# A change to a kernel

A Trainium2 kernel in raw Bass. Each change is traced through the code before it is run; then its result is given, and at the end why.

## The inputs

From the reference program:

~~~python
D_MODEL = 1024
BATCH = 1
SEQ = 1024
DEPTH = 1
DEC_BATCH = 8
DEC_SEQ = 1
PAST_LEN = 8192
PAGE_SIZE = 128
CHUNK = 128
A_WIDTH = D_MODEL
A_HEADS = 8
A_HEAD_DIM = A_WIDTH // A_HEADS
B_WIDTH = D_MODEL
B_GROUPS = 8
CONV_W = 3
FFN_HIDDEN = ((8 * D_MODEL // 3 + 255) // 256) * 256
EPS = 1e-6
IN_COLS = 2 * A_WIDTH + 3 * B_WIDTH + 2 * D_MODEL
SPLITS = (A_WIDTH, 2 * A_WIDTH, 2 * A_WIDTH + B_WIDTH, 2 * A_WIDTH + 2 * B_WIDTH,
          2 * A_WIDTH + 3 * B_WIDTH, 2 * A_WIDTH + 3 * B_WIDTH + D_MODEL)
kernel_name = "hybrid_sgu_shortconv_decoder_step"
_drawn_inputs = setup_inputs
def setup_inputs(seed: int = 0) -> dict:
    key = jax.random.key(seed)
    ks = jax.random.split(key, 24)
    f32 = jnp.float32
    nrm = lambda k, shape, s: (jax.random.normal(k, shape, f32) * s)
    gain = lambda k, shape: (1.0 + 0.05 * jax.random.normal(k, shape, f32))
    return {
        "x_prompt": nrm(ks[0], (BATCH, SEQ, D_MODEL), 1.0),
        "x_sample": nrm(ks[1], (DEC_BATCH, DEC_SEQ, D_MODEL), 1.0),
        "state_conv": nrm(ks[2], (DEPTH, DEC_BATCH, CONV_W - 1, B_WIDTH), 0.5),
        "mix_pre_g": gain(ks[3], (DEPTH, D_MODEL)),
        "mix_post_g": gain(ks[4], (DEPTH, D_MODEL)),
        "w_in": nrm(ks[5], (DEPTH, D_MODEL, IN_COLS), D_MODEL ** -0.5),
        "sgu_ln_g": gain(ks[6], (DEPTH, A_WIDTH)),
        "sgu_ln_b": nrm(ks[7], (DEPTH, A_WIDTH), 0.02),
        "w_s": nrm(ks[8], (DEPTH, A_HEADS, CHUNK, CHUNK), CHUNK ** -0.5),
        "b_s": 1.0 + nrm(ks[9], (DEPTH, A_HEADS, CHUNK), 0.1),
        "conv_w": nrm(ks[10], (DEPTH, CONV_W, B_WIDTH), CONV_W ** -0.5),
        "w_a_out": nrm(ks[11], (DEPTH, A_WIDTH, D_MODEL), A_WIDTH ** -0.5),
        "w_b_out": nrm(ks[12], (DEPTH, B_WIDTH, D_MODEL), B_WIDTH ** -0.5),
        "w_o": nrm(ks[13], (DEPTH, D_MODEL, D_MODEL), D_MODEL ** -0.5),
        "ffn_pre_g": gain(ks[14], (DEPTH, D_MODEL)),
        "ffn_post_g": gain(ks[15], (DEPTH, D_MODEL)),
        "w_gate": nrm(ks[16], (DEPTH, D_MODEL, FFN_HIDDEN), D_MODEL ** -0.5),
        "w_up": nrm(ks[17], (DEPTH, D_MODEL, FFN_HIDDEN), D_MODEL ** -0.5),
        "w_down": nrm(ks[18], (DEPTH, FFN_HIDDEN, D_MODEL), FFN_HIDDEN ** -0.5),
    }
def setup_inputs(seed=0):
    import zlib
    import numpy as np
    out = dict(_drawn_inputs(seed))
    spreads = {}
    factors = {'sgu_ln_b': 2.875}
    for name, (base, spread) in spreads.items():
        noise = np.random.default_rng([zlib.crc32(name.encode()), seed]).standard_normal(out[name].shape)
        drawn = base * np.exp(spread * noise) if base else spread * noise
        out[name] = __import__('jax').numpy.asarray(drawn.astype(out[name].dtype))
    for name, factor in factors.items():
        out[name] = (out[name] * factor).astype(out[name].dtype)
    return out
~~~

## The kernel

This version passes the check below. Parts that the changes do not touch are left out, as marked.

~~~python
from contextlib import ExitStack
import numpy as np
import concourse.bass as bass
from concourse import mybir
D = 1024
SEQ = 1024
NS = 8
KT = D // 128
FFN = 2816
EPS = 1e-6
CS = 258
CP = 260
TOK = 4 * CS
MP = KT // 2
J = FFN // 256
COL_U, COL_V, COL_B, COL_C, COL_X, COL_RA, COL_RB = (i * D for i in range(7))
X, Y, Z, W = 0, 1, 2, 3
PBANK = [Z, W, Y, X, Z, Y, X]
PLAIN_BANK = [Z, W, Y, X]
SLOT_A = [7, 5, 6, 0, 4, 1, 2, 3]
# ... lines 21 to 31 stand in the diff
FIRST_HALF_EVEN = (0, 2, 1, 3)
QORDER = {0: (1, 0, 3, 2), 1: (0, 1, 2, 3), B_A: FIRST_HALF_EVEN}
QORDER.update({b: (1, 3, 0, 2) for b in range(B_B, B_F + 2)})
QORDER.update({b: FIRST_HALF_EVEN for b in (B_D, B_D + MP, B_D + 2 * MP)})
both, only = slice(0, 2), (slice(0, 1), slice(1, 2))
RUNS = [(b, both) for b in range(B_F)]
RUNS += [(B_F, only[0]), (B_UP0, only[0]), (B_F, only[1]), (B_UP0, only[1])]
RUNS += [(b, both) for b in range(B_F + 2, B_END - 1)]
RUNS += [(B_END - 1, only[0]), (B_END - 1, only[1])]
R_LAST = len(RUNS) - 2
BASE, FIRST_RUN, LAST_RUN, SIDX = [0], {}, {}, []
for r, (b, _) in enumerate(RUNS):
    BASE.append(BASE[-1] + (4 if b in QORDER else 7))
    FIRST_RUN.setdefault(b, r)
    LAST_RUN[b] = r
    SIDX.append((SIDX[-1] if SIDX else 0) + (b not in QORDER))
BY_ACT = (0, 1, B_F, B_D)
PL_ACT, PL_DVE = [0], [0]
for b, _ in RUNS:
    PL_ACT.append(PL_ACT[-1] + 4 * (b in QORDER and b in BY_ACT))
    PL_DVE.append(PL_DVE[-1] + 4 * (b in QORDER and b not in BY_ACT))
HI_AT, SUM_BASE = [0], [0]
for b in range(B_END):
    HI_AT.append(HI_AT[-1] + (4 if b in QORDER else 7))
    SUM_BASE.append(SUM_BASE[-1] + (0 if b in QORDER else 4))
STAGE = [RAW_SLOT[b] + 1 if b in RAW_SLOT else b % 2 for b in range(B_END)]
LOADS = [STAGE[:b + 1].count(STAGE[b]) for b in range(B_END)]
def done(run, i):
    return BASE[run] + i + 1
def used(b, pos):
    run = LAST_RUN[b]
    if b not in QORDER:
        return done(run, pos)
    return done(run, max(i for i, n in enumerate(QORDER[b]) if n // 2 == pos // 2))
def places(b):
    if b == B_UP0:
        return [3, 4, 5, 6]
    return [0, 1, 2, 3] if b in QORDER else list(range(7)) if B_UP0 < b < B_D else TURNED
def freed(b, pos):
    place = places(b)[pos]
    if b == B_F + 2:
        return used(B_UP0, place - 3) if place >= 3 else done(FIRST_RUN[B_F], 0)
    if b - 1 in QORDER and place >= 4:
        return BASE[FIRST_RUN[b - 1]]
    return used(b - 1, places(b - 1).index(place))
def lo_at(b, pos):
    return HI_AT[b] + 1 + (pos if b in QORDER else LO_ORDER.index(pos))
def kps(b):
    n = max(b - B_D, 0) // MP
    return K_FIRST[n + 1] - K_FIRST[n] if b >= B_D else MP
def ht_set(j):
    return (1, 0)[j] if j < 2 else j
def slots_of(b):
# ... lines 85 to 91 stand in the diff
O_LOADS = [0, 2, 1, 3, 4, 5, 6, 7]
O_TILES = [2, 3, 8, 0, 1, 6, 7, 4, 5]
O_BANK = [4, 2, 0] * 3
O_SLOT = {1: 5, 3: 7, 5: 4, 7: 6}
# ... lines 96 to 98 left out
def build(nc, x_prompt, x_sample, state_conv, mix_pre_g, mix_post_g, w_in, sgu_ln_g, sgu_ln_b, w_s,
# ... lines 100 to 103 left out
    MUL, ADD, SUB = ALU.mult, ALU.add, ALU.subtract
    AX = mybir.AxisListType.X
    x1_dram = nc.dram_tensor("x1_dram", [9, 128, D], f32, kind="Internal").ap()
    ob_dram = nc.dram_tensor("ob_dram", [4, 128, 2, MP, CS], f32, kind="Internal").ap()
    ra_dram = nc.dram_tensor("ra_dram", [MP, 128, 4, 2, CS], f32, kind="Internal").ap()
    rb_dram = nc.dram_tensor("rb_dram", [MP, 128, 4, 2, CS], f32, kind="Internal").ap()
# ... lines 110 to 112 left out
    with ctx:
# ... lines 114 to 131 left out
        tp_f = [at(f"tp_f{s}", tp_at + s * slot_bytes, [128, 2, 2, MP, CP]) for s in range(8)]
        wv_hi_t = at("wv_hi_t", tp_at + slot_bytes, [128, KT, D], f32r)
        wv_lo_t = at("wv_lo_t", tp_at + slot_bytes + KT * D * 4, [128, KT, D], f32r)
# ... lines 135 to 137 left out
        gv = at("gv", g_at, [128, KT, D])
        mix_s = at("mix_s", g_at + KT * D * 4, [128, KT, NS])
# ... lines 140 to 146 left out
        res = [at(f"res{n}", stage_at[1] + 4096 * n, [128, D]) for n in range(2)]
# ... lines 148 to 150 left out
        x1n_rows = at("x1n_rows", sb_at, [128, D])
# ... lines 152 to 186 left out
        def slot_f(s, part, gs=both, kp=slice(0, MP)):
            return tp_f[s][:, part, gs, kp, 0:CS]
# ... lines 189 to 192 left out
        def quarter(n, k_odd, m_odd):
            return stage[n][:, k_odd::2, 128 * m_odd:128 * m_odd + 128]
        def piece(s, part, gg):
            return tp_f[s][:, part, gg].rearrange("p k c -> p (k c)")[:, 0:D]
# ... lines 197 to 205 left out
        x1_late = [at(f"x1_late{n}", stage_at[0] + n * 4096, [128, D]) for n in range(2)]
# ... lines 207 to 231 left out
        stage_r = at("stage_r", stage_at[0], [128, 2, D], f32r)
        stage_f = at("stage_f", stage_at[0], [128, 2, D])
# ... lines 234 to 236 left out
        for m, s in O_SLOT.items():
            w_o_hi[m], w_o_lo[m], w_o_raw[m] = (t.rearrange("p k c -> p (k c)")[:, 0:D]
                                                for t in (tp[:, s, 0, 1], tp[:, s, 1, 1], tp_f[s][:, 1, 1]))
# ... lines 240 to 246 left out
        def raw_part(b, pos, kp=MP):
            n = STAGE[b]
            k_odd, m_odd = divmod(pos, 2)[::-1] if b in QORDER else {0: (0, 0), 2: (1, 0), 6: (1, 1)}[pos]
            if b in RAW_SLOT:
                return raw_home(b, k_odd)[:, :, 128 * m_odd:128 * m_odd + 128]
            return stage[n][:, k_odd:2 * kp:2, 128 * m_odd:128 * m_odd + 128]
        def raw_home(b, k_odd):
            return tp_f[RAW_SLOT[b]][:, k_odd, 1].rearrange("p k c -> p (k c)")[:, 0:D].rearrange("p (k c) -> p k c", c=256)
        FIRST_SQUARES = (0, 2)
        def squares_before(e):
            return sum(n not in FIRST_SQUARES for n in range(e))
        def y_event(e):
            if e < 4:
                return divmod(QORDER[B_D + 2 * MP][e], 2) + (both,)
            a, b = ((0, 0), (1, 1), (0, 1), (1, 0))[e % 4]
# ... lines 262 to 280 left out
        raw_in = {b: sem(f"raw_in{b}") for b in RAW_SLOT}
# ... lines 282 to 297 left out
        gate_ready = sem("gate_ready")
        q_saved = [sem(f"q_saved{n}") for n in range(4)]
# ... lines 300 to 303 left out
        o_full, o_sq, o_scaled, o_packed = sem("o_full"), sem("o_sq"), sem("o_scaled"), sem("o_packed")
# ... lines 305 to 319 left out
        def _(pe):
# ... lines 321 to 499 left out
            def o_part(i, j, k):
# ... lines 501 to 513 left out
                if j == KT - 1:
                    ins.then_inc(o_full, 1)
# ... lines 516 to 609 left out
            for n, u in enumerate(Y_ORDER):
# ... lines 611 to 619 left out
        def _(sp):
# ... lines 621 to 626 left out
            def wv_load(k):
                sp.dma_start(gv[:, k, :], w_in[0, 128 * k:128 * k + 128, COL_V:COL_V + D]).then_inc(wv_in[k], 16)
            def columns(weights, col, k0=0, n=KT):
                return weights[128 * k0:128 * k0 + 128 * n, col:col + 256].rearrange("(k p) c -> p k c", p=128)
            def load(b):
                if b < B_C:
                    src = columns(w_in[0], COL_U + 256 * b)
                elif b < B_RA:
                    src = columns(w_in[0], (COL_C, COL_X, COL_B)[(b - B_C) % 3] + 256 * ((b - B_C) // 3))
                elif b < B_A:
                    src = columns(w_in[0], (COL_RA, COL_RB)[(b - B_RA) // MP] + 256 * (b % MP))
                elif b < B_F:
                    src = columns((w_a_out, w_b_out)[(b - B_A) // MP][0], 256 * (b % MP))
                elif b < B_D:
                    src = columns((w_gate, w_up)[(b - B_F) % 2][0], 256 * ((b - B_F) // 2))
                else:
                    src = columns(w_down[0], 256 * ((b - B_D) % MP), 2 * K_FIRST[(b - B_D) // MP], 2 * kps(b))
                if b in RAW_SLOT:
                    sp.wait_ge(o_full, 7)
                    for a in range(2):
                        sp.dma_start(raw_home(b, a), src[:, a::2]).then_inc(raw_in[b], 16)
                    return
                if b == B_F + 2:
                    sp.wait_ge(o_full, 9)
                elif b == B_F + 3:
                    sp.wait_ge(x1n_ready, 9)
                    sp.wait_ge(x1_saved, 16 * 9)
                elif b >= 2:
                    last = max(n for n in range(b) if STAGE[n] == STAGE[b])
                    sp.wait_ge(w_lo, HI_AT[last + 1])
                sp.dma_start(stage[STAGE[b]][:, 0:2 * kps(b), :], src).then_inc(stage_in[STAGE[b]], 16)
            x_load(0)
            wv_load(0)
            sp.dma_start(pre_gain[:, :], mix_pre_g[0:1, :].to_broadcast((128, D))).then_inc(pre_in, 16)
# ... lines 661 to 666 left out
            sp.dma_start(ln_g[0:NS, :], sgu_ln_g[0:1, :].to_broadcast((NS, D))).then_inc(ln_in, 16)
            sp.dma_start(ln_b[:, :], sgu_ln_b[0:1, :].to_broadcast((128, D))).then_inc(ln_in, 16)
# ... lines 669 to 674 left out
            sp.dma_start(mix_b[:, :, :].rearrange("p h i -> p (h i)"),
                         b_s[0:1].rearrange("a h i -> a (h i)").to_broadcast((128, D))).then_inc(mix_in, 16)
# ... lines 677 to 682 left out
            load(0)
# ... lines 684 to 688 left out
            load(1)
            load(2)
            for b in range(1, B_C + 1):
                load(b + 2)
            SPILL = (0, 3, 1, 2)
            for b in range(B_C + 1, B_RA):
                mp, kind = (b - B_C) // 3, (b - B_C) % 3
                if kind == 2:
                    for i, n in enumerate(SPILL):
                        sp.wait_ge(b_ready, 4 * mp + i + 1)
                        sp.dma_start(ob_dram[n, :, :, mp, :], q[:, n]).then_inc(q_saved[n], 16)
                load(b + 2)
            for b in range(B_RA, B_A):
                spill = (ra_dram, rb_dram)[(b - B_RA) // MP]
                for i, n in enumerate(SPILL):
                    sp.wait_ge(gate_ready, 4 * (b - B_RA) + i + 1)
                    sp.dma_start(spill[b % MP, :, n], q[:, n]).then_inc(q_saved[n], 16)
                load(b + 2)
            def ob_load(n):
                sp.wait_ge(q_saved[n], 16 * MP)
                sp.dma_start(slot_f(4 + n, 1), ob_dram[n]).then_inc(t_in[n], 16)
            def gate_load(b):
                for i, n in enumerate(SPILL if B_A + 1 < b <= B_B else QORDER[max(b - 1, B_A)]):
                    if b == B_A:
                        sp.wait_ge(q_saved[n], 16 * 3 * MP)
                    elif b - 1 in QORDER:
                        sp.wait_ge(pl_dve, PL_DVE[b - 1] + i + 1)
                    else:
                        sp.wait_ge(a_gated, 4 * (b - 2 - B_A) + i + 1)
                    sp.dma_start(q[:, n], (ra_dram, rb_dram)[(b - B_A) // MP][b % MP, :, n]).then_inc(gate_in[n], 16)
            gate_load(B_A)
            for b in range(B_A, B_F):
                if b == B_A + 1:
                    sp.wait_ge(prod_done, BASE[B_A + 1])
                    ob_load(1)
                if b + 2 < B_F:
                    load(b + 2)
                if b == B_B - 1:
                    for i, n in enumerate((3, 0, 2)):
                        sp.wait_ge(prod_done, done(b, i))
                        ob_load(n)
                if b + 1 < B_F:
                    gate_load(b + 1)
            def o_load(m):
                if m == 0:
                    sp.wait_ge(w_lo, HI_AT[B_F - 1])
                elif m != 2:
                    sp.wait_ge(prod_done, done(B_F - 1, {1: 1, 3: 1, 4: 2, 5: 3, 6: 3, 7: 3}[m]))
# ... lines 737 to 751 left out
            sp.dma_start(pre2_gain, ffn_pre_g[0:1, :].to_broadcast((128, D)).rearrange("p (n c) -> p n c", n=2)).then_inc(pre2_in, 16)
            for m in O_LOADS:
                o_load(m)
            res_load(0)
            res_load(1)
            sp.wait_ge(pl_dve, PL_DVE[B_F])
            sp.dma_start(post_gain, mix_post_g[0:1, :].to_broadcast((128, D)).rearrange("p (n c) -> p n c", n=4)).then_inc(post_in, 16)
            for i in range(7):
                x1_save(i)
                res_load(i + 2)
            load(B_F)
            load(B_UP0)
            x1_save(7)
            load(B_F + 2)
            x1_save(8)
            load(B_F + 3)
            for i, n in enumerate(QORDER[B_UP0]):
                sp.wait_ge(pl_dve, PL_DVE[LAST_RUN[B_UP0]] + i + 1)
                sp.dma_start(hid_dram[n, 0, :, :, 0, :], q[:, n]).then_inc(hid_saved[n], 16)
            def spill_hidden(j, i):
                n = SPILL[i]
# ... lines 773 to 775 left out
            def spill_totals(j):
                k = max(k for k in range(3) if K_FIRST[k] <= j)
                for i, t in enumerate(HT_ORDER):
# ... lines 779 to 788 left out
            def total_load(n, t, free):
                sp.wait_ge(ht_saved[t], 16 * K_FIRST[n + 1])
                operand_load(n, ht_dram[t, n], total_in[t], t, free)
            EARLY = (B_D - 5, B_D + 1, B_D + MP + 1)
            for b in range(B_F + 2, B_END):
                last = b + 1 in (B_D, B_D + MP, B_D + 2 * MP)
                if b + 2 < B_END and not last:
                    load(b + 2)
                r, j, n = LAST_RUN[b], (b - B_F) // 2, (b + 1 - B_D) // MP
                spills = b < B_D and (b - B_F) % 2
                if last:
                    t_load(n, 0, done(r, 0))
                    total_load(n, 0, done(r, 1))
                    t_load(n, 2, done(r, 2))
                if spills:
                    spill_hidden(j, 0)
                if last:
                    total_load(n, 1, done(r, 3))
                    total_load(n, 2, done(r, 4))
                    load(b + 2)
                if spills:
                    spill_hidden(j, 1)
                if last:
                    t_load(n, 3, done(r, 5))
                if spills:
                    spill_hidden(j, 2)
                if last:
                    total_load(n, 3, done(r, 6))
                if spills:
                    spill_hidden(j, 3)
                    spill_totals(j)
                if b == B_F + 3:
                    sp.wait_ge(ft_sum, 4)
                    sp.wait_ge(f_lo, 8)
# ... lines 823 to 826 left out
                if b in EARLY:
                    n = EARLY.index(b)
                    t_load(n, 1, BASE[LAST_RUN[(B_UP0, B_D, B_D + MP)[n]] + 1])
# ... lines 830 to 847 left out
            sp.wait_ge(prod_done, done(LAST_RUN[B_D + 2 * MP], 3))
# ... lines 849 to 851 left out
            sp.wait_ge(w_lo, HI_AT[B_END - 1])
            x1_load(4)
            x1_load(5)
            sp.wait_ge(prod_done, done(R_LAST, 2))
            x1_load(6)
            x1_load(7)
            sp.wait_ge(prod_done, done(R_LAST, 5))
            x1_load(SAMPLES)
            for n, u in enumerate(Y_ORDER[:-1]):
                y_store(n, u, slice(0, D))
            y_store(8, 7, slice(0, 512))
            y_store(8, 7, slice(512, D))
# ... lines 864 to 868 left out
        def _(pool):
# ... lines 870 to 875 left out
            for part, (smp, ready) in enumerate(((smp_hi, xn_hi_done), (smp_lo, xn_lo_done))):
# ... lines 877 to 885 left out
            def rest(b, p):
                kp = kps(b)
                hi, lo = w_ring(b, p, kp)
                pool.wait_ge(w_hi, HI_AT[b] + p + 1)
                if b in QORDER or p in (0, 2, 6):
                    src = raw_part(b, p, kp)
                else:
                    src = ring(ring_f, b, p, kp)
                    pool.wait_ge(s_sum, SUM_BASE[b] + {1: 2, 3: 4, 4: 3, 5: 4}[p])
                pool.tensor_tensor(lo, src, hi.bitcast(f32), SUB).then_inc(w_lo, 1)
            def prepare(b):
                for p in range(4) if b in QORDER else LO_ORDER:
                    rest(b, p)
            for b in range(B_F):
                prepare(b)
            for i, m in enumerate(O_LOADS):
                pool.wait_ge(o_hi, i + 1)
                pool.tensor_tensor(w_o_lo[m], w_o_raw[m], w_o_hi[m].bitcast(f32), SUB).then_inc(o_lo, 1)
            for part, (smp, ready) in enumerate(((smp_hi, h_hi), (smp_lo, h_lo))):
# ... lines 905 to 910 left out
            prepare(B_UP0)
            def sum_square(e):
                if e not in FIRST_SQUARES:
                    m, b, gs = y_event(e)
                    n = squares_before(e)
                    pool.wait_ge(y_sq, e + 1)
                    if n:
                        pool.wait_ge(y_added, n)
                    total = ysum(b)[:, gs]
                    pool.tensor_tensor(total, total, ysq(n % 2)[:, gs], ADD).then_inc(y_added, 1)
            for b in range(B_F + 2, B_END):
                if b > B_D + 2 * MP:
                    e = 4 * (b - 1 - B_D - 2 * MP)
                    rest(b, 0)
                    rest(b, 2)
                    rest(b, 1)
                    sum_square(e)
                    rest(b, 4)
                    sum_square(e + 1)
                    rest(b, 3)
                    rest(b, 5)
                    sum_square(e + 2)
                    rest(b, 6)
                    sum_square(e + 3)
                else:
                    prepare(b)
            for e in range(12, 20):
                sum_square(e)
# ... lines 939 to 943 left out
            for v in range(0, 18, 3):
# ... lines 945 to 949 left out
                pool.tensor_tensor(y, y, y_tmp[v // 3 % 2][0:rows, :], ADD).then_inc(y_pool, 1)
# ... lines 951 to 954 left out
        def total_rows(n, gg):
            return tp_f[SLOT_A[4 + n]][:, 1, gg, :, 0:256].rearrange("p k (h d) -> p k h d", h=2)
        def total_samples(n):
            return tp_f[SLOT_A[4 + n]][:, 1, :, :, 256:CS]
# ... lines 959 to 969 left out
        H_STEPS = [(mp, n) for mp in range(MP) for n in QORDER[B_B]]
        @block.scalar
        def _(act):
# ... lines 973 to 990 left out
            def hi(b, p):
                kp = kps(b)
                if b in RAW_SLOT:
                    act.wait_ge(raw_in[b], 32)
                    src = raw_part(b, p, kp)
                elif b in QORDER or p in (0, 2, 6):
                    act.wait_ge(stage_in[STAGE[b]], 16 * LOADS[b])
# ... lines 998 to 1001 left out
                if b == B_UP0:
                    act.wait_ge(o_full, 9)
# ... lines 1004 to 1008 left out
            def prepare(b, first=0, last=7):
                for p in range(first, min(last, 4 if b in QORDER else 7)):
                    hi(b, p)
            def s1(r):
                gs = RUNS[r][1]
                act.wait_ge(prod_done, done(r, 0))
# ... lines 1015 to 1048 left out
            def u_plain(r, i, bank):
                act.wait_ge(prod_done, done(r, i))
# ... lines 1051 to 1085 left out
            for r in range(B_C, B_RA):
                s1(r)
                prepare(r + 1)
            def a_split(n):
# ... lines 1090 to 1092 left out
                else:
                    act.wait_ge(prod_done, done(B_A - 1, {0: 0, 2: 2, 3: 5}[n]))
# ... lines 1095 to 1097 left out
            def gate(n, ready, r):
                act.wait_ge(ready, SIDX[r])
                act.activation(q[:, n], q[:, n], ACT.Sigmoid).then_inc(gate_ready, 1)
# ... lines 1101 to 1105 left out
            for r in range(B_RA, B_A):
                last = r == B_A - 1
# ... lines 1108 to 1126 left out
                if r == B_RA + 1:
# ... lines 1128 to 1139 left out
                else:
                    prepare(r + 1, 6)
                gate(2, c21_done, r)
            def b_split(n):
                act.wait_ge(t_in[n], 16)
                act.activation(slot(4 + n, 0), slot_f(4 + n, 1), ACT.Copy).then_inc(b_hi, 1)
            at_split(3)
            prepare(B_A + 1, 0, 2)
            at_split(2)
            prepare(B_A + 1, 2)
            for r in range(B_A + 1, B_B):
                s1(r)
                if r < B_B - 1:
                    prepare(r + 1, 0, 5)
                    if r == B_A + 1:
                        b_split(1)
                    prepare(r + 1, 5)
# ... lines 1157 to 1163 left out
            def h_split(mp, i):
                n = QORDER[B_B][i]
                act.wait_ge(h_ready, 4 * mp + i + 1)
                act.wait_ge(prod_done, BASE[B_B])
# ... lines 1168 to 1171 left out
            for mp in range(MP):
                b = B_B + mp
# ... lines 1174 to 1193 left out
            def o_square(i):
                rows = rows_of(O_TILES[i])
                act.wait_ge(o_full, i + 1)
# ... lines 1197 to 1203 left out
            def x1n_keep(i):
# ... lines 1205 to 1212 left out
                else:
# ... lines 1214 to 1217 left out
                    else:
                        for n, bank in enumerate((first, second)):
                            ins = act.activation(dst[:, 4 * n:4 * n + 4], ps[:, bank, :].rearrange("p (k c) -> p k c", c=128), ACT.Copy)
                ins.then_inc(x1n_kept, 1)
            def f_split(c):
                b, gg = O_CHUNKS[c]
                act.wait_ge(x1n_kept, (3, 5, 7, 9)[c])
                if gg:
                    act.wait_ge(o_full, 9)
                for a in range(2):
                    act.activation(tp[:, 4 + 2 * a + b, 0, gg, :, 0:CS], x1n_part(a, b, gg), ACT.Copy).then_inc(f_hi, 1)
            def silu_plain(r, i):
                n, gs = QORDER[B_F][i], RUNS[r][1]
                act.wait_ge(prod_done, done(r, i))
# ... lines 1232 to 1250 left out
            x1_square(4)
            x1n_keep(3)
            o_square(5)
            x1_square(5)
            x1n_keep(4)
            o_square(6)
            f_split(1)
            x1_square(6)
            x1n_keep(5)
            o_square(7)
            prepare(B_F, 0, 2)
            x1_square(7)
            prepare(B_F, 2)
            x1n_keep(6)
            r = FIRST_RUN[B_F]
            o_square(8)
            x1n_keep(7)
            prepare(B_UP0, 0, 3)
            f_split(2)
            x1_square(8)
# ... lines 1271 to 1274 left out
            prepare(B_UP0, 3)
# ... lines 1276 to 1291 left out
            def t_split(n, s):
                ks = slice(0, kps(B_D + MP * n))
                if s < 4:
                    act.wait_ge(total_in[s], 32 * (n + 1))
                else:
                    act.wait_ge(t_in[s - 4], 16 + 32 * (n + 1))
                act.activation(slot(s, 0, both, ks), slot_f(s, 1, both, ks), ACT.Copy).then_inc(t_hi, 1)
            def t_begin(n, r, nb):
                s1(r)
                t_split(n, 4)
                prepare(nb, 0, 1)
                t_split(n, 0)
                prepare(nb, 1, 2)
                t_split(n, 6)
                prepare(nb, 2)
            for j in range(1, J):
                b = B_F + 2 * j
                r = FIRST_RUN[b]
                if j == J - 1:
                    t_split(0, 5)
                s1(r)
# ... lines 1313 to 1341 left out
            def down_copy(r, i):
                n = QORDER[B_D][i]
                act.wait_ge(prod_done, done(r, i))
# ... lines 1345 to 1347 left out
            for b in range(B_D, B_END - 1):
                r, (kb, mp) = FIRST_RUN[b], divmod(b - B_D, MP)
                if mp == 0:
                    for i, s in enumerate((7, 1, 2, 3)):
                        t_split(kb, s)
# ... lines 1353 to 1374 left out
                else:
                    s1(r)
                    prepare(b + 1)
                    if mp == MP - 2:
                        t_split(kb + 1, 5)
# ... lines 1380 to 1408 left out
        def _(dve):
            links = [0]
            def link(ins):
                links[0] += 1
                ins.then_inc(chain, 1)
                dve.wait_ge(chain, links[0])
            def rsqrt(y, a, t):
                link(dve.tensor_scalar(y.bitcast(i32), a.bitcast(i32), -0.5, float(0x5F3759DF), MUL, ADD))
                for _ in range(3):
                    link(dve.tensor_tensor(t, y, y, MUL))
                    link(dve.scalar_tensor_tensor(t, t, -0.5, a, MUL, MUL))
                    link(dve.scalar_tensor_tensor(y, t, 1.5, y, ADD, MUL))
            def scale_rows(i):
                rows = rows_of(V_TILES[i])
                a, y, w = (small[0:rows, 20 + n:21 + n] for n in range(3))
                dve.wait_ge(sumsq, i + 1)
                link(dve.tensor_scalar(a, small[0:rows, i:i + 1], 1.0 / D, EPS, MUL, ADD))
                rsqrt(y, a, w)
                dve.wait_ge(pre_in, 16)
                dve.scalar_tensor_tensor(x_norm[i % 2][0:rows, :], x_rows[i % 2][0:rows, :], y, pre_gain[0:rows, :], MUL, MUL).then_inc(x_scaled, 1)
# ... lines 1429 to 1438 left out
            def v_layer_norm(i):
# ... lines 1440 to 1443 left out
                link(dve.bn_stats(small[0:rows, 30:36], v[:, 512:1024]))
                link(dve.bn_aggr(small[0:rows, 36:38], small[0:rows, 24:36]))
                a, y, w = (small[0:rows, 40 + n:41 + n] for n in range(3))
                link(dve.tensor_scalar(a, small[0:rows, 37:38], EPS, None, ADD))
                rsqrt(y, a, w)
                dve.tensor_scalar(v, v, small[0:rows, 36:37], y, SUB, MUL).then_inc(v_norm, 1)
# ... lines 1450 to 1459 left out
            for i in range(9):
# ... lines 1461 to 1466 left out
                if i == 0:
                    dve.wait_ge(v_norm, 1)
                    dve.wait_ge(ln_in, 32)
                    link(dve.tensor_tensor(v_smp[0:NS, :], v_smp[0:NS, :], ln_g[0:NS, :], MUL))
                    dve.tensor_tensor(v_smp[0:NS, :], v_smp[0:NS, :], ln_b[0:NS, :], ADD).then_inc(vs_ready, 1)
                if i == 7:
# ... lines 1473 to 1476 left out
                    link(dve.tensor_tensor(mix_s[:, :, :], ps[:, 5, 0:NS * KT].rearrange("p (k b) -> p k b", k=KT),
                                           ws00[:, :].unsqueeze(2).to_broadcast((128, KT, NS)), MUL))
                    dve.tensor_tensor(mix_s[:, :, :], mix_s[:, :, :], mix_b[:, :, 0:1].to_broadcast((128, KT, NS)), ADD).then_inc(const_copied, 1)
            def tx_total(n):
                x_q0, x_q1, x_q2, x_q3, t1, t2, t3, t4 = SLOT_A
                q1, q3 = slot_f(t3, 1), slot_f(t3, 0)
                if n == 0:
                    dve.tensor_tensor(q1, slot_v(x_q1, 0), slot_v(x_q1, 1), ADD)
                    link(dve.tensor_tensor(q3, slot_v(x_q3, 0), slot_v(x_q3, 1), ADD))
                    link(dve.tensor_tensor(slot_f(t1, 1), q1, slot_v(x_q0, 0), SUB))
                    ins = dve.tensor_tensor(slot_f(t1, 1), slot_f(t1, 1), slot_v(x_q0, 1), SUB)
                elif n == 1:
                    dve.wait_ge(tx_sum, 1)
                    ins = dve.tensor_tensor(slot_f(t2, 1), q3, slot_f(t1, 1), SUB)
                elif n == 2:
                    ins = dve.tensor_tensor(slot_f(t3, 1), q3, q1, SUB)
                else:
                    dve.wait_ge(tx_sum, 2)
                    link(dve.tensor_tensor(slot_f(t4, 1), slot_v(x_q2, 0), slot_f(t2, 1), SUB))
                    ins = dve.tensor_tensor(slot_f(t4, 1), slot_f(t4, 1), slot_v(x_q2, 1), ADD)
                ins.then_inc(tx_sum, 1)
            def tx_rest(n):
                dve.wait_ge(tx_hi, n + 1)
                s = SLOT_A[4 + n]
                dve.tensor_tensor(slot(s, 1), slot_f(s, 1), slot_v(s, 0), SUB).then_inc(tx_lo, 1)
            def sums(b, i):
                if b in QORDER:
                    return
                kp, p = kps(b), (1, 3, 4, 5)[i]
                dve.wait_ge(prod_done, freed(b, p))
                dve.wait_ge(stage_in[STAGE[b]], 16 * LOADS[b])
                a11, a12, a21, a22 = (quarter(STAGE[b], k_odd, m_odd)[:, 0:kp] for k_odd, m_odd in ((0, 0), (1, 0), (0, 1), (1, 1)))
                out = ring(ring_f, b, p, kp)
                if i == 0:
                    ins = dve.tensor_tensor(out, a21, a22, ADD)
                elif i == 1:
                    dve.wait_ge(s_sum, SUM_BASE[b] + 1)
                    ins = dve.tensor_tensor(out, ring(ring_f, b, 1, kp), a11, SUB)
                elif i == 2:
                    ins = dve.tensor_tensor(out, a11, a21, SUB)
                else:
                    dve.wait_ge(s_sum, SUM_BASE[b] + 2)
                    ins = dve.tensor_tensor(out, a12, ring(ring_f, b, 3, kp), SUB)
                ins.then_inc(s_sum, 1)
            def c11(r, dst):
                gs = RUNS[r][1]
                dve.wait_ge(prod_done, done(r, 2))
                dve.wait_ge(s1_done, SIDX[r])
                dve.tensor_tensor(dst, reg(Y, gs), s_a[:, gs], ADD).then_inc(c11_done, 1)
            def u1(r):
                gs = RUNS[r][1]
                dve.wait_ge(prod_done, done(r, 3))
                dve.wait_ge(c11_done, SIDX[r])
                dve.tensor_tensor(s_a[:, gs], reg(X, gs), s_a[:, gs], ADD).then_inc(u1_done, 1)
            def u3(r, dst):
                gs = RUNS[r][1]
                dve.wait_ge(u1_done, SIDX[r])
                dve.tensor_tensor(dst, reg(W, gs), s_a[:, gs], ADD).then_inc(u3_done, 1)
            def u2(r):
                gs = RUNS[r][1]
                dve.wait_ge(prod_done, done(r, 4))
                dve.wait_ge(u3_done, SIDX[r])
                dve.tensor_tensor(s_a[:, gs], reg(Z, gs), s_a[:, gs], ADD).then_inc(u2_done, 1)
            def c22(r, dst):
                gs = RUNS[r][1]
                dve.wait_ge(u2_done, SIDX[r])
                dve.tensor_tensor(dst, reg(W, gs), s_a[:, gs], ADD).then_inc(c22_done, 1)
            def c12(r, dst):
                gs = RUNS[r][1]
                dve.wait_ge(u3_done, SIDX[r])
                dve.wait_ge(prod_done, done(r, 5))
                dve.tensor_tensor(dst, reg(Y, gs), dst, ADD).then_inc(c12_done, 1)
            def c21(r, dst):
                gs = RUNS[r][1]
                dve.wait_ge(prod_done, done(r, 6))
                dve.tensor_tensor(dst, reg(X, gs), s_a[:, gs], ADD).then_inc(c21_done, 1)
            def mix_evict(m, r):
                heads = gv[:, :, 128 * m:128 * m + 128]
                dve.wait_ge(mixed, m + 1)
                dve.scalar_tensor_tensor(heads, bank_pair(2 * r), par[:, P_LN + m:P_LN + m + 1],
                                         mix_b[:, m:m + 1, :].to_broadcast((128, 8, 128)), MUL, ADD).then_inc(mix_out, 1)
            def u_product(m, b, src):
                smp = mix_s[:, m].rearrange("p (g b i) -> p b g i", g=2, b=2)[:, b]
                dve.wait_ge(mix_out, m + 1)
                dve.tensor_tensor(smp, smp, src[:, :, 256:CS], MUL)
                for gg in range(2):
                    heads = gv[:, 4 * gg + 2 * b:4 * gg + 2 * b + 2, 128 * m:128 * m + 128]
                    ins = dve.tensor_tensor(heads, heads, src[:, gg, 0:256].rearrange("p (h d) -> p h d", h=2), MUL)
                ins.then_inc(u_prod, 1)
            def u_plain(r, i):
                n = QORDER[r][i]
# ... lines 1568 to 1573 left out
            dve.tensor_tensor(mix_b[:, :, :], mix_b[:, :, :], bank_pair(4), ADD).then_inc(bias_ready, 1)
# ... lines 1575 to 1581 left out
            mix_evict(1, Y)
            mix_evict(2, X)
            u_plain(0, 2)
            tx_rest(0)
            u_plain(0, 3)
            mix_evict(3, X)
            tx_total(3)
            u_plain(1, 0)
            mix_evict(4, Z)
            sums(2, 0)
            u_plain(1, 1)
            sums(2, 1)
            sums(2, 2)
            tx_rest(1)
            u_plain(1, 2)
            mix_evict(5, W)
            sums(2, 3)
            tx_rest(2)
            u_plain(1, 3)
            tx_rest(3)
            for r in range(2, B_C):
                at_r = 4 * (r - 2)
                sums(r + 1, 0)
                dve.wait_ge(u_prod, 4 * r)
                c11(r, q[:, 0])
                u1(r)
# ... lines 1608 to 1628 left out
            def middle(r, nb, dst):
                u1(r)
                u3(r, dst)
                sums(nb, 1)
                u2(r)
            def c_run(r, mp):
                sums(r + 1, 0)
                for n in range(4):
                    if mp:
                        dve.wait_ge(q_saved[n], 16 * mp)
# ... lines 1639 to 1645 left out
            def cx_product(m, a, b, x, n):
                smp = tail[:, 2:2 + NS, m].rearrange("p (g b i) -> p b g i", g=2, b=2)[:, b]
                rows = c_in[:, a, 2:2 + SEQ].rearrange("p (g b t) -> p b g t", g=2, b=2)[:, b]
                dve.tensor_tensor(smp, x[:, :, 256:CS], q[:, n, :, 256:CS], MUL)
                return dve.tensor_tensor(rows, x[:, :, 0:256], q[:, n, :, 0:256], MUL)
            def conv(mp, a, taps):
# ... lines 1652 to 1658 left out
                for k in taps:
                    tap = par[:, P_CONV + KT * k + m:P_CONV + KT * k + m + 1]
                    rows = c_in[:, a, k:k + SEQ].rearrange("p (g b t) -> p g b t", g=2, b=2)
                    if k:
                        dve.wait_ge(conv_step, 3 * m + k)
                        for gg in range(2):
                            dve.scalar_tensor_tensor(out_s[:, gg], smp[k][:, gg], tap, out_s[:, gg], MUL, ADD)
                            ins = dve.scalar_tensor_tensor(out[:, gg], rows[:, gg], tap, out[:, gg], MUL, ADD)
# ... lines 1667 to 1693 left out
            def b_run(r, mp):
# ... lines 1695 to 1699 left out
                dve.tensor_tensor(q[:, 0], s_b[:, :], q[:, 0], MUL).then_inc(b_ready, 1)
# ... lines 1701 to 1711 left out
                dve.tensor_tensor(q[:, 3], s_b[:, :], q[:, 3], MUL).then_inc(b_ready, 1)
# ... lines 1713 to 1715 left out
                dve.tensor_tensor(q[:, 1], s_c[:, :], q[:, 1], MUL).then_inc(b_ready, 1)
# ... lines 1717 to 1719 left out
                dve.tensor_tensor(q[:, 2], s_b[:, :], q[:, 2], MUL).then_inc(b_ready, 1)
# ... lines 1721 to 1734 left out
            def at_total(n):
                dve.wait_ge(prod_done, done(B_A - 1, (1, 3, 4, 6)[n]))
# ... lines 1737 to 1744 left out
            def at_rest(n):
                s = SLOT_A[4 + n]
                dve.wait_ge(tx_hi, (5, 6, 8, 7)[n])
                dve.tensor_tensor(slot(s, 1), slot_f(s, 1), slot_v(s, 0), SUB).then_inc(tx_lo, 1)
            for n, r in enumerate(range(B_RA, B_A)):
                last = r == B_A - 1
# ... lines 1751 to 1754 left out
                for i in range(4):
                    dve.wait_ge(q_saved[i], 16 * (MP + n))
# ... lines 1757 to 1772 left out
            def a_plain(i):
                n = QORDER[B_A][i]
                dve.wait_ge(prod_done, done(B_A, i))
# ... lines 1776 to 1778 left out
                dve.tensor_tensor(g[:, n // 2, n % 2], reg(PLAIN_BANK[i], both), q[:, n], MUL).then_inc(pl_dve, 1)
            def a_gate(r, n, src, ready):
                mp = r - B_A
                dve.wait_ge(ready, SIDX[r])
                dve.wait_ge(gate_in[n], 16 * (mp + 1))
                dve.tensor_tensor(g[:, 2 * mp + n // 2, n % 2], src, q[:, n], MUL).then_inc(a_gated, 1)
            def b_rest(i):
                n = QORDER[B_B][i]
                dve.wait_ge(b_hi, i + 1)
                dve.tensor_tensor(slot(4 + n, 1), slot_f(4 + n, 1), slot_v(4 + n, 0), SUB).then_inc(b_lo, 1)
            at_total(3)
            a_rest(3)
            a_plain(0)
            at_rest(0)
            at_total(2)
            a_plain(1)
            sums(B_A + 1, 0)
            at_rest(1)
            a_plain(2)
            sums(B_A + 1, 1)
            sums(B_A + 1, 2)
            at_rest(2)
            a_plain(3)
            sums(B_A + 1, 3)
            at_rest(3)
            dve.wait_ge(tail_saved, 16 * (1 + NS))
            for r in range(B_A + 1, B_B):
                last = r == B_B - 1
                at_r = 4 * (r - B_A - 1)
# ... lines 1808 to 1830 left out
                if r == B_A + 1:
# ... lines 1832 to 1835 left out
            def h_rest(step):
                mp, i = divmod(step, 4)
                n = QORDER[B_B][i]
                dve.wait_ge(h_hi, step + 1)
                dve.tensor_tensor(slot(n, 1, both, mp), g[:, 2 * mp + n // 2, n % 2], slot_v(n, 0, both, mp), SUB).then_inc(h_lo, 1)
            for mp, r in enumerate(range(B_B, B_F)):
                for i, n in enumerate(QORDER[r]):
                    step, part, tmp = 4 * mp + i, g[:, 2 * mp + n // 2, n % 2], (s_b, s_c)[i % 2]
                    dve.wait_ge(prod_done, done(r, i))
# ... lines 1845 to 1847 left out
                    dve.tensor_tensor(tmp, reg(PLAIN_BANK[i], both), q[:, n], MUL).then_inc(pl_dve, 1)
                    dve.wait_ge(pl_dve, PL_DVE[r] + i + 1)
                    dve.tensor_tensor(part, part, tmp, ADD).then_inc(h_ready, 1)
# ... lines 1851 to 1853 left out
            def o_root(i, col, ready):
# ... lines 1855 to 1857 left out
                link(dve.tensor_scalar(a, small[0:rows, col:col + 1], 1.0 / D, EPS, MUL, ADD))
                rsqrt(y, a, w)
                return y
            def x1(i):
# ... lines 1862 to 1867 left out
                dve.scalar_tensor_tensor(on_rows[0:rows], o_rows, y, post_gain[0:rows], MUL, MUL).then_inc(o_scaled, 1)
                dve.wait_ge(o_scaled, i + 1)
                dve.wait_ge(res_in[i % 2], 16 * (i // 2 + 1))
                dve.tensor_tensor(sums, sums, on_rows[0:rows], ADD).then_inc(x1_done, 1)
            def x1_norm(i):
# ... lines 1873 to 1879 left out
                dve.scalar_tensor_tensor(dst, src, y, pre2_gain[0:rows], MUL, MUL).then_inc(x1n_ready, 1)
# ... lines 1881 to 1894 left out
            def up_plain(r, i):
                n, gs = QORDER[B_UP0][i], RUNS[r][1]
                dve.wait_ge(prod_done, done(r, i))
                dve.wait_ge(pl_act, PL_ACT[r - 1] + i + 1)
                dve.tensor_tensor(q[:, n, gs], reg(PLAIN_BANK[i], gs), q[:, n, gs], MUL).then_inc(pl_dve, 1)
            def ft_total(n):
                dve.wait_ge(x1n_kept, 9)
                if n == 0:
                    ins = dve.tensor_tensor(slot_f(0, 1), x1n_both(0, 1), x1n_both(0, 0), SUB)
                elif n == 1:
                    dve.wait_ge(ft_sum, 1)
                    ins = dve.tensor_tensor(slot_f(1, 1), x1n_both(1, 1), slot_f(0, 1), SUB)
                elif n == 2:
                    dve.wait_ge(prod_done, done(LAST_RUN[B_F], 3))
                    ins = dve.tensor_tensor(slot_f(2, 1), x1n_both(1, 1), x1n_both(0, 1), SUB)
                else:
                    dve.wait_ge(ft_sum, 2)
                    ins = dve.tensor_tensor(slot_f(3, 1), x1n_both(1, 0), slot_f(1, 1), SUB)
# ... lines 1913 to 1939 left out
            def t_rest(n, s):
                ks = slice(0, kps(B_D + MP * n))
                dve.wait_ge(t_hi, 8 * n + T_HI.index(s) + 1)
# ... lines 1943 to 1951 left out
            for j in range(1, J):
# ... lines 1953 to 1971 left out
                def hidden(n, i, ready):
                    dve.wait_ge(silu_ready, 4 * (j - 1) + 1 + i)
                    dve.wait_ge(ready, SIDX[r + 1])
                    dve.tensor_tensor(hq[:, n], hq[:, n], q[:, n], MUL).then_inc(hid_ready, 1)
# ... lines 1976 to 2010 left out
            def down_add(r, i):
# ... lines 2012 to 2016 left out
                dve.wait_ge(prod_done, done(r, i))
                dve.tensor_tensor(part, part, reg(PLAIN_BANK[i], both), ADD).then_inc(pl_dve, 1)
# ... lines 2019 to 2033 left out
            def gather(m, b, src, gs, ready):
                dve.tensor_tensor(g[:, m, b, gs], g[:, m, b, gs], src[:, gs], ADD).then_inc(ready, 1)
            def down_rest(r, ready, count, n=None):
                b, gs = RUNS[r]
                m = 2 * ((b - B_D) % MP)
                nb = b + 1 if r < R_LAST else B_D
# ... lines 2040 to 2070 left out
            def y_root_of(n):
# ... lines 2072 to 2074 left out
                dve.tensor_scalar(base, total, 1.0 / D, EPS, MUL, ADD).then_inc(y_base, 1)
# ... lines 2076 to 2079 left out
                dve.scalar_tensor_tensor(inv_y, tmp, 1.5, inv_y, ADD, MUL).then_inc(y_rooted, 1)
                dve.wait_ge(y_rooted, n + 1)
            def y_unit(v):
# ... lines 2083 to 2087 left out
                dve.scalar_tensor_tensor(y, ps[0:rows, y_bank(v), :], y_scale_of(u), y, MUL, ADD).then_inc(y_done, 1)
# ... lines 2089 to 2144 left out
~~~

## The check

Each version is built for the chip and then run in the instruction-level simulator with its race detector on. The run must end, and the outputs must be finite and agree with the reference within bounds. A version can fail by a data race, a semaphore race, a deadlock, NaN or inf, wrong values, a read of memory that it has not written, or a refusal by the build. The simulator fills memory that was never written with NaN and refuses most reads of bytes that still belong to an earlier tile.

## Change 1, to the kernel above

~~~diff
--- before.py
+++ after.py
@@ -21,11 +21,12 @@
 SLOTS_A = [SLOT_A[s] for s in (0, 4, 2, 5, 6, 3, 7)]
 SLOTS_B = [4, 0, 6, 1, 2, 7, 3]
 SUM_AT = {1: 1, 3: 2, 4: 3, 5: 4}
-LO_ORDER = [0, 2, 1, 4, 3, 5, 6]
+LO_ORDER = [0, 2, 1, 3, 4, 5, 6]
 TURNED = [4, 5, 6, 0, 1, 2, 3]
 B_U, B_C, B_RA, B_RB, B_A, B_B, B_F = 0, 4, 16, 20, 24, 28, 32
 B_UP0 = B_F + 1
-RAW_SLOT = {B_F: 1, B_UP0: 3}
+RAW_SLOT = {B_F: 0, B_UP0: 3}
+RAW_HALF = {B_F: 0, B_UP0: 1}
 B_D = B_F + 2 * J
 B_END = B_D + 3 * MP
 K_FIRST = [0, J - 2 * MP, J - MP, J]
@@ -85,7 +86,7 @@
     return SLOTS_A if b < B_B else SLOTS_B
 def quarter_slot(b, q):
     return SLOT_A[q] if b < B_B else q + 4
-T_HI = (5, 4, 0, 6, 7, 1, 2, 3)
+T_HI = (5, 4, 6, 0, 7, 1, 2, 3)
 V_TILES = [8, 0, 1, 2, 3, 4, 5, 6, 7]
 HT_ORDER = (0, 2, 1, 3)
 O_CHUNKS = [(1, 0), (0, 0), (1, 1), (0, 1)]
~~~

### Trace

1. The diff, hunk by hunk:
 - `LO_ORDER` swaps positions 3 and 4, which alters Pool's `prepare` and the `w_lo` counts from `lo_at`.
 - `RAW_SLOT[B_F]` moves from 1 to 0. This touches `raw_home`, `raw_part`, `STAGE` and `LOADS`.
 - `RAW_HALF` is a new name.
 - `T_HI` swaps 0 and 6, which alters the `t_hi` counts in `t_rest`.

2. Does the new Pool order wait on itself? `rest(b, 3)` waits for `SUM_BASE[b] + 4`, and position 4 needs only 3. DVE `sums(b, 3)` waits for `freed(b, 5)`, the previous run's product, plus `stage_in` and sum 2. None of those is this block's `w_lo`. In `prepare` the swap closes.

3. Does every Pool path follow `LO_ORDER`? For `b > B_D + 2 * MP` the calls are written out: `rest(b, 0)`, 2, 1, 4, 3, 5, 6. The fourth increment there belongs to position 4. `lo_at(b, 3)` was `HI_AT[b] + 5` and is now `HI_AT[b] + 4`, met while `rest(b, 3)` may still be running. With B_D = 32 + 22 = 54 this concerns b = 63 to 65. A consumer using `lo_at` for position 3 reads lo weights unordered with Pool. The PE lines that call it are left out, but the helper and the increments disagree. This is late in the kernel.

4. `T_HI`: `t_begin` issues `t_split` of 4, 0, 6 in that order, after an earlier 5. The actual order is 5, 4, 0, 6, then 7, 1, 2, 3. `T_HI.index(6)` is now 2, so `t_rest` for slot 6 waits `8 * n + 3`, which slot 0's split meets. `t_rest` could read slot 6's hi half before ACT writes it. `t_begin` issues the splits 4, 0, 6 on a strict FIFO, so the count really names slot 0. The rest of `t_rest` is left out, but its printed wait no longer covers slot 6. This starts at the first down block.

5. `RAW_HALF` is read by no changed line; `raw_home` still indexes half 1: `tp_f[RAW_SLOT[b]][:, k_odd, 1]`. So B_F's raw weights go to slot 0, both parts, gg = 1.

6. Who still reads slot 0, gg = 1? `h_rest` writes `slot(n, 1, both, mp)` from `g[:, 2 * mp + n // 2, n % 2]`, so slot n holds feature parity n // 2 and token half b = n % 2. Rows are arranged `(g b t)` with t = 256, so 128-row tiles 4 and 5 are g = 1, b = 0, and their operands lie in slots 0 and 2, gg = 1. Tiles 6 and 7 are g = 1, b = 1, in slots 1 and 3.

7. `O_TILES = [2, 3, 8, 0, 1, 6, 7, 4, 5]`. After seven `o_full` increments tiles 6 and 7 are finished, which freed old slots 1 and 3. Tiles 4 and 5 are entries 7 and 8, reported by `o_full` 8 and 9. The load waits only `sp.wait_ge(o_full, 7)`, then starts two DMAs into slot 0, parts 0 and 1. Slot 3 for B_UP0 stays sound.

8. Does an earlier SP wait order the load after those tiles? SP comes from `x1_save(6)` and `res_load(8)`, whose bodies are left out. `x1(6)` follows the seventh tile. ACT's `x1_square(6)` precedes `o_square(7)`, the first ACT wait for count 8, so the ACT side supplies no ordering with tiles 4 and 5. `load(B_F + 2)`, later on SP, still waits for `o_full` 9 explicitly. No printed line supplies count 9 before `load(B_F)`. PE reads of h in slot 0 and the DMA write are therefore unordered. The Trainium skill's page on DMA names the completion semaphore as the ordering an author has; here the needed wait is for PE, and 7 is two short.

9. `STAGE[b]` is `RAW_SLOT[b] + 1`. B_F formerly got 2, outside the real stages 0 and 1; it now gets 1. `load(B_F)` increments `raw_in`, never `stage_in[1]`. For b = 35 = B_F + 3, `LOADS` counts sixteen odd blocks 1 to 31, B_F, and 35 itself: 18. ACT `hi(35, 0)` waits `stage_in[1] >= 288`, while seventeen loads give 272. Would `load(37)` supply the rest? It waits for `w_lo` at `HI_AT[36]`, which needs Pool on block 35, which needs `w_hi` from that ACT step. The cycle is closed: a hang if the run gets there.

10. Is block 35 reached before the slot 0 access? `load(B_F)` precedes `load(B_F + 3)` on SP, and the hang needs the latter's block. The slot 0 conflict is therefore met first. Could `raw_part` itself hang? ACT waits `raw_in[b] >= 32`, and two DMAs give 32; closed.

11. Ranking: the B_F load over slot 0, gg = 1 while tiles 4 and 5 may be read comes first; next the certain hang at block 35; then the `t_hi` and `w_lo` counts. The forecast is a data race in the output projection. The remaining doubt is whether left-out lines order tiles 4 and 5 before `x1_save(6)`, in which case the hang would be the first failure.

Verdict before the run: it fails with a data race (chance of passing: 2 in 100).

### Result

The version failed with a data race.

~~~text
RaceCondition: Single-core race (core 0)
WRITE(tp_f0_50) without proper synchronization with prior op READ(tp_49) which is PE instruction #6600, but this WRITE is only synchronized with PE instructions through #6596. The current op is SDMA packets on HWDGE queue of SP (qSPDynamicHW) engines 0,1,2,3,4,5,6,7,8,9,10,11,12,13,14,15 (#172 on engine 0).
Prior Instruction I-7271 :  PE Matmult out=[dt.float32@ps_set+1536:[[4096, 128], [1, 512]]] in=[dt.float32r@ring_lo_68_set+1536:[[3584, 128], [1, 512]], dt.float32r@tp_49_set+1820:[[33280, 128], [1, 128]]] start_tensor_calc=False stop_tensor_calc=False tile_size=(128, 128) tile_position=(0, 0) 
Current Instruction I-14021 :  SP DMACopy wait:S[o_full]>=7 out=[dt.float32@tp_f0_50_set+1040:[[4160, 128], [256, 4], [1, 256]]] in=[dt.float32@in_w_gate_set:[[2816, 128], [720896, 4], [1, 256]]] queue=qSPDynamicHW mode=Copy oob_is_err=True cce_op=AluOpType.bypass single_packet=False ant_dge_precooked=True  update:S[raw_in32]+=16
~~~

## Trying a fix

Steps 5 to 7 hold: the SP write to `tp_f0_50` at +1040 is slot 0, half 1, ordered through PE #6596; PE #6600 reads +1820 there. `raw_home` must honour `RAW_HALF`; `o_full` 7 covers half 0. Steps 3, 4 and 9 name the other slips.

~~~diff
--- before.py
+++ after.py
@@ -56,5 +56,5 @@
     HI_AT.append(HI_AT[-1] + (4 if b in QORDER else 7))
     SUM_BASE.append(SUM_BASE[-1] + (0 if b in QORDER else 4))
-STAGE = [RAW_SLOT[b] + 1 if b in RAW_SLOT else b % 2 for b in range(B_END)]
+STAGE = [RAW_SLOT[b] + 2 if b in RAW_SLOT else b % 2 for b in range(B_END)]
 LOADS = [STAGE[:b + 1].count(STAGE[b]) for b in range(B_END)]
 def done(run, i):
@@ -253,5 +253,5 @@
             return stage[n][:, k_odd:2 * kp:2, 128 * m_odd:128 * m_odd + 128]
         def raw_home(b, k_odd):
-            return tp_f[RAW_SLOT[b]][:, k_odd, 1].rearrange("p k c -> p (k c)")[:, 0:D].rearrange("p (k c) -> p k c", c=256)
+            return tp_f[RAW_SLOT[b]][:, k_odd, RAW_HALF[b]].rearrange("p k c -> p (k c)")[:, 0:D].rearrange("p (k c) -> p k c", c=256)
         FIRST_SQUARES = (0, 2)
         def squares_before(e):
@@ -927,7 +927,7 @@
                     rest(b, 1)
                     sum_square(e)
-                    rest(b, 4)
                     sum_square(e + 1)
                     rest(b, 3)
+                    rest(b, 4)
                     rest(b, 5)
                     sum_square(e + 2)
@@ -1302,7 +1302,7 @@
                 t_split(n, 4)
                 prepare(nb, 0, 1)
+                t_split(n, 6)
                 t_split(n, 0)
                 prepare(nb, 1, 2)
-                t_split(n, 6)
                 prepare(nb, 2)
             for j in range(1, J):
@@ -1901,4 +1901,5 @@
             def ft_total(n):
                 dve.wait_ge(x1n_kept, 9)
+                dve.wait_ge(w_lo, HI_AT[B_F + 1])
                 if n == 0:
                     ins = dve.tensor_tensor(slot_f(0, 1), x1n_both(0, 1), x1n_both(0, 0), SUB)
~~~

Half 0 of slot 0 serves tiles 0 and 1, finished by count 5, so 7 suffices. Stages 2 and 5 stay clear of 0 and 1, and Pool and ACT now follow `LO_ORDER` and `T_HI`. The `w_lo` wait puts `ft_total(0)` behind Pool's reads of the raw weights. The risks are a left-out user of that half, and left-out waits that hold fixed counts; they weigh moderately. Chance of passing: 62 in 100.

The patched version passed the check.

The run confirms that half 0 of slot 0 may be overwritten after `o_full` 7 in the simulator; the patched version was not run on a chip. The patch cures the fault and keeps all four edits of the change. The hunks for stages, Pool order, `t_begin` and `ft_total` were not tested alone. Whether the added `w_lo` wait is needed rests on left-out lines, so it may be surplus order. Position 1 of `prepare` now comes after both splits.

## Why change 1 failed

An overwrite must be ordered after every earlier reader of the exact slot and half that it fills. The rule comes from the code and the message. Before the change slot 1, half 1 held the operand for tiles 6 and 7, finished at count 7, so the same wait line was sufficient.

The results on a chip could be wrong too: the overview of the Trainium skill calls unsynchronised access to the same memory a real hazard, and late matmuls could read `w_gate` bytes.

The trace in hindsight. Steps 6 to 8 decided it. Step 8 rested on left-out bodies, `x1_save` and `res_load`; the message settles its doubt, since it shows PE ordered only up to a point before the matmuls of tiles 4 and 5 had ended.

The hang at block 35 and the two count faults of steps 3 and 4 were found by reading and never shown by a run. The patched version has none of them: `RAW_SLOT[b] + 2` gives stages 2 and 5, the unrolled Pool order puts `rest(b, 3)` before `rest(b, 4)`, and `t_begin` splits 6 before 0.

To carry over. When a buffer is moved onto another slot whose old contents are still being read, work out which units read that exact slot and half, and compare the last one's place in the issue order with the count the load waits for. When a table of orders or stage numbers changes, recount every hand-unrolled loop and load count that uses it.
